# A change to a kernel

A Trainium2 kernel in raw Bass. Each change is traced through the code before it is run; then its result is given, and at the end why.

## The inputs

From the reference program:

~~~python
D_MODEL = 1024
BATCH = 1
SEQ = 256
DEPTH = 2
N_A_LAYERS = DEPTH // 2
N_B_LAYERS = DEPTH - N_A_LAYERS
MIX_W = D_MODEL
MEM_LEN = 256
MEM_HEADS = 4
MEM_HEAD_DIM = 64
MEM_W = MEM_HEADS * MEM_HEAD_DIM
SEQ_MIX_W = MIX_W - MEM_W
HGRN_EXPAND = 128
HGRN_HEADS = SEQ_MIX_W // HGRN_EXPAND
HGRN_DK = HGRN_EXPAND
HGRN_DV = SEQ_MIX_W // HGRN_HEADS
HGRN_CHUNK = 64
SB_HEAD_DIM = 64
SB_HEADS = SEQ_MIX_W // SB_HEAD_DIM
SB_BLOCK = 128
A_IN_W = 4 * SEQ_MIX_W + MEM_W
B_IN_W = SEQ_MIX_W + MEM_W
N_GROUPS = 4
EXPERTS_PER_GROUP = 4
N_EXPERTS = N_GROUPS * EXPERTS_PER_GROUP
TOP_K_IN_GROUP = 2
D_EXPERT = 256
DEEPNORM_ALPHA = (2 * DEPTH) ** 0.25
DEEPNORM_BETA = (8 * DEPTH) ** -0.25
LN_EPS = 1e-5
RMS_EPS = 1e-6
DEPTH_2 = 1
N_MIXERS = 2
N_ATTN_LAYERS = (DEPTH_2 + N_MIXERS - 1) // N_MIXERS
N_SSM_LAYERS = DEPTH_2 // N_MIXERS
ATTN_HEAD_DIM = 64
ATTN_HEADS = D_MODEL // ATTN_HEAD_DIM
Q_BLOCK = 128
SSM_EXPAND = 2
SSM_D_INNER = SSM_EXPAND * D_MODEL
SSM_HEAD_DIM = 64
def setup_inputs(seed=0):
    out = dict(first_inputs(seed))
    for name, value in second_inputs(seed + 1).items():
        if name != "x":
            out[name + "_2"] = value
    return out
def setup_inputs(seed=0):
    import zlib
    import numpy as np
    out = dict(_drawn_inputs(seed))
    spreads = {}
    factors = {'mem': 3.185,
     'a_gnorm': 8.0,
     'w_mem_kv': 3.141,
     'b_group': 8.0,
     'b_router': 8.0,
     'ln_mix_b_2': 2.844,
     'ffn_conv_b_2': 8.0,
     'ln_ffn_b_2': 2.956,
     'ple_b_gate_2': 24.108}
    for name, (base, spread) in spreads.items():
        noise = np.random.default_rng([zlib.crc32(name.encode()), seed]).standard_normal(out[name].shape)
        drawn = base * np.exp(spread * noise) if base else spread * noise
        out[name] = __import__('jax').numpy.asarray(drawn.astype(out[name].dtype))
    for name, factor in factors.items():
        out[name] = (out[name] * factor).astype(out[name].dtype)
    return out
~~~

## The kernel

This version passes the check below. Parts that the changes do not touch are left out, as marked.

~~~python
from contextlib import ExitStack
import concourse.bass as bass
from concourse import mybir
F32 = mybir.dt.float32
F32R = mybir.dt.float32r
I32 = mybir.dt.int32
I8 = mybir.dt.int8
ALU = mybir.AluOpType
ACT = mybir.ActivationFunctionType
AX = mybir.AxisListType.X
P = 128
D = 1024
T = 256
TB = T // P
# ... lines 15 to 21 left out
PAIRS = GROUPS // 2
PER_GROUP = 4
EXPERTS = GROUPS * PER_GROUP
FFN = 2816
FC = FFN // P
ALPHA = 4 ** 0.25
ALPHA_2 = 2 ** 0.25
LN_EPS = 1e-5
RMS_EPS = 1e-6
HG_SCALE = 128 ** -0.5
HD_SCALE = 0.125
NEG = -1e30
HALF = 2048
RING = 4
AHEAD = 3
LEVELS = (64, 32, 16, 8, 4, 2, 1)
STEPS = len(LEVELS) + 2
_sizes = [("A_F", 3), ("A_Q", 3), ("A_IG", 6), ("A_QM", 1), ("MK0", 1), ("MV0", 1),
          ("O0", 4), ("MK1", 1), ("MV1", 1), ("E0", 48), ("B_K", 3), ("B_V", 3), ("B_Q", 3), ("B_QM", 1), ("O1", 4), ("E1", 48),
          ("C_Q", 4), ("C_K", 4), ("C_V", 4), ("O2", 4), ("UP", 22), ("DN", 11), ("PP", 1), ("PG", 4)]
AT = {}
_n = 0
for _name, _k in _sizes:
    AT[_name] = _n
    _n += _k
HALVES = _n
GROUP_ORDER = [("G", 0, 0), ("G", 0, 1), ("G", 1, 0), ("G", 1, 1), ("G", 2, 0), ("G", 2, 1), ("D", 0, 0),
               ("G", 3, 0), ("G", 3, 1), ("D", 1, 0), ("D", 2, 0), ("D", 3, 0)]
G_AT = {0: 0, 1: 2, 2: 4, 3: 7}
D_AT = {0: 6, 1: 9, 2: 10, 3: 11}
PER_G = len(GROUP_ORDER)
UNITS = {}
_order = []
def _unit(name, h, n, banks, who):
    UNITS[name] = (h, n, banks, who)
    _order.append(name)
for _j in range(3):
    _unit(f"A_F{_j}", AT["A_F"] + _j, 1, [_j], "v")
for _j in range(3):
    _unit(f"A_Q{_j}", AT["A_Q"] + _j, 1, [(3 + _j) % 4], "a")
for _j, _w in enumerate("aaa"):
    _unit(f"A_IG{_j}", AT["A_IG"] + 2 * _j, 2, [[2, 3], [0, 1], [2, 3]][_j], _w)
_unit("A_QM", AT["A_QM"], 1, [0], "a")
_unit("MK0", AT["MK0"], 1, [1], "a")
_unit("MV0", AT["MV0"], 1, [2], "a")
_unit("O00", AT["O0"], 2, [0, 1], "v")
_unit("O01", AT["O0"] + 2, 2, [2, 3], "v")
_unit("MK1", AT["MK1"], 1, [4], "a")
_unit("MV1", AT["MV1"], 1, [5], "a")
for _j in range(3):
    _unit(f"B_K{_j}", AT["B_K"] + _j, 1, [_j], "ava"[_j])
_unit("B_V0", AT["B_V"], 2, [0, 1], "av")
_unit("B_V1", AT["B_V"] + 2, 1, [2], "v")
for _j in range(3):
    _unit(f"B_Q{_j}", AT["B_Q"] + _j, 1, [[3, 0, 1][_j]], "ava"[_j])
_unit("B_QM", AT["B_QM"], 1, [2], "v")
_unit("O10", AT["O1"], 2, [0, 1], "v")
_unit("O11", AT["O1"] + 2, 2, [2, 3], "v")
for _j in range(4):
    _unit(f"C_Q{_j}", AT["C_Q"] + _j, 1, [_j], "avav"[_j])
for _j in range(4):
    _unit(f"C_K{_j}", AT["C_K"] + _j, 1, [_j], "avav"[_j])
# ... lines 84 to 92 left out
    last = {}
# ... lines 94 to 97 left out
class Tally:
    def __init__(self, eng, sem):
        self.eng, self.sem, self.n, self.dyn = eng, sem, 0, None
# ... lines 101 to 104 left out
    def settle(self, but=0):
# ... lines 106 to 112 left out
    def leave(self, count):
        assert self.n - self.at == self.per, (self.n - self.at, self.per)
        self.n, self.dyn = self.at + self.per * count, None
def build(nc, a, out, FAST_LIMIT=P):
    ctx = ExitStack()
    with ctx:
# ... lines 119 to 121 left out
        def sem(name):
            if name not in sems:
                sems[name] = ctx.enter_context(nc.semaphore(name))
            return sems[name]
        raw = sb("raw", [P, RING, HALF])
# ... lines 127 to 135 left out
        perm = sb("perm", [P, TB, 2 * P], F32R)
        perm_t = sb("perm_t", [P, 2, T], F32R)
# ... lines 138 to 146 left out
        before = sb("before", [P, P])
# ... lines 148 to 172 left out
        slot_gate = sb("slot_gate", [P, 2, 4])
        arena = sb("arena", [P, 9216])
        psum = ctx.enter_context(nc.psum_tensor("psum", [P, 8, 512], F32))
# ... lines 176 to 193 left out
        hi_split = sem("hi_split")
        lo_split = sem("lo_split")
        half_used = sem("half_used")
# ... lines 197 to 205 left out
        def _(sp):
# ... lines 207 to 230 left out
            def experts(layer):
                nonlocal h
                assert h == AT[f"E{layer}"]
# ... lines 234 to 236 left out
                with sp.Fori(0, GROUPS) as g:
                    for n, (kind, j, half) in enumerate(GROUP_ORDER):
                        sp.wait_ge(lo_split, g * PER_G + (h + n - RING + 1))
# ... lines 240 to 248 left out
                h += GROUPS * PER_G
# ... lines 250 to 311 left out
            assert h == HALVES
# ... lines 313 to 322 left out
        def _(pool):
# ... lines 324 to 337 left out
            def keep(tile, op, fill, base, step, mult, n=P):
                own.did(pool.affine_select(out=tile, in_=tile, compare_op=op, fill=fill, base=base,
# ... lines 340 to 348 left out
            own.did(pool.iota(slot_no[:], pattern=[[1, P]], base=0, channel_multiplier=0,
# ... lines 350 to 352 left out
            for i, L in enumerate(LEVELS):
# ... lines 354 to 356 left out
                own.link(pool.affine_select(out=up, in_=up, compare_op=ALU.is_ge, fill=0.0, base=0,
                                            pattern=[[-2 * L, nb], [0, L]], channel_multiplier=1))
                own.link(pool.affine_select(out=up, in_=up, compare_op=ALU.is_ge, fill=0.0, base=L - 1,
# ... lines 360 to 362 left out
            own.link(pool.affine_select(out=dg, in_=dg, compare_op=ALU.is_equal, fill=0.0, base=0,
# ... lines 364 to 399 left out
        c_rows = perm[:].rearrange("p b t -> p (b t)")[:, 0:384]
# ... lines 401 to 406 left out
        A_HALVES = list(range(AT["A_IG"], AT["O0"]))
        N_STEPS = 3 * STEPS
        def decayed(st):
            p, i = divmod(st, STEPS)
            return (STEPS - 1) * p + min(i + 1, STEPS - 1)
        ends = {UNITS[u][0] + UNITS[u][1] - 1: u for u in _order}
        def mem_work(layer, h):
            return (ar(0, 4, 2, T) if layer == 0 else ar(6656, 2, 2, T))[:, h % 4 if layer == 0 else h % 2, :, :]
        B_UNITS = [("S", 0), ("S", 1), ("M", 0), ("S", 2), ("S", 3), ("M", 1), ("S", 4), ("S", 5)]
        C_UNITS = [("F", p) for p in range(8)]
        SLOTS = 4
        def slot(u):
            return 2 * (u % SLOTS)
        r_log = rt[:, 0:40].rearrange("p (b e) -> p b e", b=2)
        r_g = rt[:, 40:48].rearrange("p (b e) -> p b e", b=2)
        r_eq = rt[:, 48:56]
        r_cum = rt[:, 56:64]
        r_og = rt[:, 64:72].rearrange("p (b e) -> p b e", b=2)
        r_t16 = rt[:, 72:104].rearrange("p (b g e) -> p b g e", b=2, g=4)
        r_e = rt[:, 104:112].rearrange("p (b e) -> p b e", b=2)
        r_o1 = rt[:, 112:120].rearrange("p (b e) -> p b e", b=2)
        r_o2 = rt[:, 120:128].rearrange("p (b e) -> p b e", b=2)
        r_m = rt[:, 128:144].rearrange("p (n b) -> p n b", b=2)
        r_g4 = rt[:, 144:152].rearrange("p (b e) -> p b e", b=2)
        r_gate = rt[:, 160:192].rearrange("p (b g e) -> p b g e", b=2, g=4)
        r_pos = rt[:, 192:204].rearrange("p (n g) -> p n g", g=4)
        r_i4 = rt[:, 208:216].rearrange("p (b e) -> p b e", b=2)
# ... lines 434 to 440 stand in the diff
            return psum[:, 6 + c, :].rearrange("p (k t) -> p k t", t=P)
        def slots_x(v):
            return v.rearrange("p b (k t) -> p (b k) t", t=2 * P)
        def small_parts(part):
            both = [(r_w[:, l, :, part, :], small_w[:, l, :].rearrange("p (k e) -> p k e", k=KC)) for l in range(2)]
            return both + [(f_w[:, :, part, :], small_w[:, 2, 0:128].rearrange("p (k e) -> p k e", k=KC))]
        @block.tensor
        def _(pe):
            def mm(o, l, r, start, stop, skip=False):
                return pe.matmul(o, l, r, start=start, stop=stop, skip_group_check=skip)
            def free(name):
                for u in free_waits(name):
                    for who, s in (("a", drained_a), ("v", drained_v)):
                        if who in UNITS[u][3]:
                            pe.wait_ge(s, drained_by(u, who))
            def passes(hi, lo, whi, wlo):
                return ((hi, whi), (hi, wlo), (lo, whi))
            def fm_half(name, xh, xl, s=None):
                h, _, banks, _ = UNITS[name]
                free(name)
                pe.wait_ge(lo_split, h + 1)
                fm_products(h, banks[0], xh, xl, s)
            def fm_products(h, bank, xh, xl, s=None):
                wh, wl = (w_half(h, w).rearrange("p (k n) -> p k n", k=8) for w in (w_hi, w_lo))
                for c in range(2):
                    for k in range(KC):
                        if s is not None and c == 0 and k % 4 == 0:
# ... lines 468 to 472 left out
                last.then_inc(half_used, 1)
            def tm256(name, xh, xl):
# ... lines 475 to 484 left out
                last.then_inc(half_used, 1)
            def tm_half(h, half, banks, xh, xl):
# ... lines 487 to 494 left out
                last.then_inc(half_used, 1)
# ... lines 496 to 536 left out
            def a_step(st):
# ... lines 538 to 547 left out
                for hh in range(2):
                    if i == len(LEVELS):
                        last = mm(bank[:, P * hh:P * hh + P], x[:, hh, 0:P], x[:, hh, P:T], True, True)
                        continue
# ... lines 552 to 614 left out
            def project(layer, s):
# ... lines 616 to 618 left out
                for j in range(2):
                    tm_tile(f"O{layer}{j}", xt_hi, xt_lo, s)
# ... lines 621 to 635 left out
            def start_sums(c):
                for b in range(TB):
                    for i, x in enumerate((mt_hi, mt_lo)):
                        at = D * b + 512 * c
                        mm(psum[:, 2 * c + b, :], ident_r[:], x[:].rearrange("p k t -> p (k t)")[:, at:at + 512],
                           i == 0, False, skip=True)
            def experts(layer):
                s = {n: sem(f"{n}{layer}") for n in MOE_SEMS}
                base = AT[f"E{layer}"]
                zeros_row = zeros_r[:].rearrange("p (o n) -> p o n", o=1).to_broadcast([P, 4, P])
                small_logits(r_w[:, layer, :, :, :], 20, r_both, 6 + 6 * layer)
                pe.wait_ge(drained_v, drained_by(f"O{layer}1", "v"))
                pe.wait_ge(sem("x_rest"), layer + 1)
                start_sums(0)
                pe.wait_ge(sem("group_ready"), layer + 1)
                og = rt[:, 64:72]
                mm(psum[:, 5, 0:4], before[:], og[:, 0:4], True, True)
                mm(psum[:, 5, 4:8], ones[:], og[:, 0:4], True, False)
                mm(psum[:, 5, 4:8], before[:], og[:, 4:8], False, True)
                mm(psum[:, 5, 8:12], ones[:], og[:, 0:4], True, False)
                mm(psum[:, 5, 8:12], ones[:], og[:, 4:8], False, True).then_inc(sem("counted"), 1)
                start_sums(1)
                pe.wait_ge(sem("placed"), layer + 1)
                load = pe.value_load(load_max[0:1, 0:1], min_val=0, max_val=T)
                def gather(i):
                    pe.wait_ge(s["perm_ready"], i + 1)
                    for q in range(2):
# ... lines 663 to 668 stand in the diff
                        for k in range(4 * r, 4 * r + 4):
                            o = psum[:, 4 + k // 2, T * (k % 2):T * (k % 2) + T]
                            n = 0
                            for b in range(TB):
                                for x in (mt_hi, mt_lo):
                                    xv = x[:].rearrange("p k t -> p (k t)")
                                    last = mm(o, xv[:, D * b + P * k:D * b + P * k + P], perm[:, b, :],
# ... lines 676 to 690 stand in the diff
                        pe.wait_ge(s["y_lo"], of_group(i, q, n + 1, 2))
                        for b in range(TB):
                            for y in (xt_hi, xt_lo):
                                mm(psum[:, 2 * n + b, :], perm_t[:, q, P * b:P * b + P],
                                   y[:, 4 * n:4 * n + 4, P * q:P * q + P], False, False, skip=True)
                def group(i, q, dense):
                    nb = TB if dense else 1
                    e0 = 16 * layer
                    def gu_bank(j, b):
                        return 4 + 2 * (j % 2) + b if dense else 4 + j % 2
                    def gate_up(j):
                        if j >= 2:
                            pe.wait_ge(sem("ht_hi_ready"), of_group(i, q, e0 + j - 1, PER_GROUP))
                            pe.wait_ge(sem("ht_lo_ready"), of_group(i, q, e0 + j - 1, PER_GROUP))
                        for half in range(2):
                            if j == 0 and q == 0 and not dense:
                                pe.wait_ge(s["xg_hi"], i * 2 + (half + 1))
                                pe.wait_ge(s["xg_lo"], i * 2 + (half + 1))
                            h = base + G_AT[j] + half
                            pe.wait_ge(lo_split, of_group(i, q, h + 1, PER_G))
                            wh, wl = (w_half(h, w).rearrange("p (k n) -> p k n", k=4) for w in (w_hi, w_lo))
                            for b in range(nb):
                                for kk in range(4):
                                    k = 4 * half + kk
                                    at = P * b if dense else P * q
                                    ts = slice(at, at + P)
                                    for n, (x, w) in enumerate(passes(xt_hi[:, k, ts], xt_lo[:, k, ts],
# ... lines 718 to 720 left out
                            last.then_inc(half_used, 1)
                    def turn_h(j):
                        pe.wait_ge(sem("h_ready"), of_group(i, q, e0 + j + 1, PER_GROUP))
                        for f in range(2):
                            for b in range(nb):
                                last = pe.transpose(
                                    psum[:, gu_bank(j, 0), P * nb * f + P * b:P * nb * f + P * b + P],
                                    ex_h[:, j % 2, b, P * f:P * f + P], ident[:])
                        last.then_inc(sem("h_turned"), 1)
                    def down(j):
                        pe.wait_ge(sem("ht_hi_ready"), of_group(i, q, e0 + j + 1, PER_GROUP))
                        pe.wait_ge(sem("ht_lo_ready"), of_group(i, q, e0 + j + 1, PER_GROUP))
                        h = base + D_AT[j]
                        pe.wait_ge(lo_split, of_group(i, q, h + 1, PER_G))
                        wh, wl = (w_half(h, w).rearrange("p (k n) -> p k n", k=2) for w in (w_hi, w_lo))
                        for c in range(2):
                            for b in range(nb):
                                for f in range(2):
                                    ts = slice(P * b, P * b + P)
                                    for n, (x, w) in enumerate(passes(
                                            ht_hi[:, j % 2, f, ts], ht_lo[:, j % 2, f, ts],
                                            wh[:, f, 512 * c:512 * c + 512], wl[:, f, 512 * c:512 * c + 512])):
                                        if dense:
                                            last = mm(psum[:, 2 * c + b, :], x, w, False, False, skip=True)
                                        else:
                                            last = mm(psum[:, 6 + c, :], x, w, j == 0 and f == 0 and n == 0,
                                                      j == 3 and f == 1 and n == 2)
                            if c == 0 and j == 3 and not dense:
                                last.then_inc(s["y_sum"], 1)
                        last.then_inc(half_used, 1)
# ... lines 751 to 756 stand in the diff
                    turn_h(1)
                    down(0)
                    gate_up(3)
                    turn_h(2)
                    down(1)
                    turn_h(3)
                    down(2)
                    down(3)
                    if q and not dense:
                        scatter(i, 1)
                with pe.If(load < FAST_LIMIT + 1):
                    with pe.Fori(0, PAIRS) as i:
                        gather(i)
                        for q in range(2):
                            group(i, q, False)
                with pe.Else():
                    with pe.Fori(0, PAIRS) as i:
                        for q in range(2):
                            group(i, q, True)
                for q in range(4):
                    last = mm(psum[:, q, :], zeros_r[:], zeros_row, False, True, skip=True)
                last.then_inc(sem("moe_done"), 1)
            project(0, 4)
            fm_half("MK1", mt_hi, mt_lo)
            tm256("MV1", mt_hi, mt_lo)
            pe.wait_ge(drained_a, drained_by("MV1", "a"))
            turn_normed(6, 0)
# ... lines 784 to 914 left out
            with pe.Fori(0, FC // 4) as i:
                for j in range(2):
                    pe.wait_ge(sem("ff_free"), i * 2 + (j + 1))
                    up_pair(j, AT["UP"] + 2 * j, i)
            pe.wait_ge(sem("ff_free"), 11)
            up_pair(0, AT["UP"] + 20)
            def row_half(h, xh, xl, bank, first, last_one):
# ... lines 922 to 932 left out
                last.then_inc(half_used, 1)
# ... lines 934 to 958 left out
        def _(act):
            own = Tally(act, sem("act_own"))
            done = [0]
            def fn(o, i, f, **kw):
                return act.activation(o, i, f, **kw)
            def round_to(upto):
                while done[0] < min(upto, HALVES):
                    h = done[0]
                    act.wait_ge(raw_in[h % RING], 32 * (h // RING + 1))
                    if h >= RING:
                        act.wait_ge(half_used, h - RING + 1)
                    fn(w_half(h, w_hi), w_half(h, raw), ACT.Copy).then_inc(hi_split, 1)
                    done[0] += 1
            def used(h):
                round_to(h + 1 + AHEAD)
                act.wait_ge(half_used, h + 1)
            def split_set(s, n=4):
                act.wait_ge(tr_done, s + 1)
                dst, c0 = (mt_hi, 4 * (s - 2)) if s in (2, 3) else (mt_hi, 6) if s == 20 else (xt_hi, 4 * (s % 2))
                fn(dst[:, c0:c0 + n, :].rearrange("p k t -> p (k t)"),
                   psum[:, 4 + 2 * (s % 2):4 + 2 * (s % 2) + n // 2, :].rearrange("p b n -> p (b n)"), ACT.Copy)\
                    .then_inc(tr_hi, 1)
            def copy_unit(name, dst, bank, scale=1.0, f=ACT.Copy):
                used(UNITS[name][0] + UNITS[name][1] - 1)
# ... lines 983 to 995 left out
            for v, w in small_parts(0):
                last = fn(v, w, ACT.Copy)
# ... lines 998 to 1000 left out
            for j in range(3):
                used(AT["A_F"] + j)
# ... lines 1003 to 1014 left out
            def a_drain(name):
                if name == "A_IG0":
                    used(UNITS[name][0] + 1)
                    for b in range(TB):
                        last = fn(mixed[:, b, 0:512], psum[:, UNITS[name][2][b], :], ACT.Copy)
                    last.then_inc(drained_a, 1)
                elif name == "A_IG1":
                    used(UNITS[name][0] + 1)
                    for b in range(TB):
                        bank = psum[:, UNITS[name][2][b], :]
                        fn(mixed[:, b, 512:768], bank[:, 0:256], ACT.Copy)
                        last = fn(hg[:, b, 0:256], bank[:, 256:512], ACT.Silu)
                    last.then_inc(drained_a, 1)
                elif name == "A_IG2":
                    used(UNITS[name][0] + 1)
# ... lines 1030 to 1042 left out
            for n, h in enumerate(A_HALVES):
# ... lines 1044 to 1047 left out
                round_to(h + AHEAD)
# ... lines 1049 to 1056 left out
                    last = fn(mem_work(layer, h)[:, b, :], psum[:, bank, T * b:T * b + T], ACT.Exp,
                              bias=peak[:, c:c + 1], accum_out=total[:, c:c + 1])
                last.then_inc(sem("mem_prob"), 1)
            def mem_pt(layer, h, bank):
                act.wait_ge(sem("mem_turned"), 4 * layer + h + 1)
                fn(mem_work(layer, h).rearrange("p m t -> p (m t)"), psum[:, bank, :], ACT.Copy)\
                    .then_inc(sem("mem_pt"), 1)
            for h in range(4):
                mem_exp(0, h, 4 + h)
            for p in range(3):
                act.wait_ge(sem("hg_out"), p + 1)
                fn(sq[:, p, :], psum[:, p, :], ACT.Square).then_inc(sem("squared"), 1)
            for h in range(4):
                mem_pt(0, h, 4 + h)
            def experts(layer):
                base, e0 = AT[f"E{layer}"], 16 * layer
                s = {n: sem(f"{n}{layer}") for n in MOE_SEMS}
                act.wait_ge(ln_done, 4 * layer + 2)
                fn(mt_hi[:].rearrange("p k t -> p (k t)"), x_res[:].rearrange("p b d -> p (b d)"), ACT.Copy)\
                    .then_inc(sem("x_rounded"), 1)
                act.wait_ge(sem("logits_t"), layer + 1)
                fn(logits_t[0:40, :], psum[0:40, 4, 0:T], ACT.Copy).then_inc(sem("logits_copied"), 1)
                act.wait_ge(sem("group_log"), layer + 1)
                fn(rt[:, 40:48], rt[:, 40:48], ACT.Exp).then_inc(sem("group_exp"), 1)
                act.wait_ge(sem("expert_log"), layer + 1)
                fn(rt[:, 104:112], rt[:, 104:112], ACT.Exp).then_inc(sem("expert_exp"), 1)
                act.preload_act_table_set("silu_and_others")
                round_to(base + 3)
# ... lines 1085 to 1100 stand in the diff
                    def rnd(upto):
                        while mark[0] < upto:
                            h = base + mark[0]
                            act.wait_ge(raw_in[h % RING],
                                        of_group(i, q, 32 * (h // RING + 1), 32 * PER_G // RING))
                            act.wait_ge(half_used, of_group(i, q, h - RING + 1, PER_G))
                            fn(w_half(h, w_hi), w_half(h, raw), ACT.Copy).then_inc(hi_split, 1)
                            mark[0] += 1
                    def used_g(n):
                        rnd(n + 1 + AHEAD)
                        act.wait_ge(half_used, of_group(i, q, base + n + 1, PER_G))
                    def gu_bank(j, b):
                        return 4 + 2 * (j % 2) + b if dense else 4 + j % 2
                    def silu(j):
                        used_g(G_AT[j] + 1)
                        if j >= 2:
                            act.wait_ge(sem("h_ready"), of_group(i, q, e0 + j - 1, PER_GROUP))
                        for b in range(nb):
                            last = fn(ex_s[:, j % 2, b, :], psum[:, gu_bank(j, b), 0:256], ACT.Silu)
                        last.then_inc(sem("silu_ready"), 1)
                    def h_round(j):
                        act.wait_ge(sem("h_turned"), of_group(i, q, e0 + j + 1, PER_GROUP))
                        if j >= 2:
                            act.wait_ge(half_used, of_group(i, q, base + D_AT[j - 2] + 1, PER_G))
                        fn(ht_hi[:, j % 2, :, 0:P * nb],
                           psum[:, gu_bank(j, 0), 0:2 * P * nb].rearrange("p (f t) -> p f t", f=2), ACT.Copy)\
                            .then_inc(sem("ht_hi_ready"), 1)
# ... lines 1128 to 1136 left out
                    rnd(PER_G + 2)
                    if not dense:
                        for c in range(2):
                            if c:
                                act.wait_ge(half_used, of_group(i, q, base + 12, PER_G))
                            else:
                                act.wait_ge(s["y_sum"], of_group(i, q, 1, 1))
                            fn(xt_hi[:, 4 * c:4 * c + 4, P * q:P * q + P], y_tile(c), ACT.Copy)\
                                .then_inc(s["y_hi"], 1)
                    rnd(PER_G + 3)
# ... lines 1147 to 1155 left out
                done[0] += GROUPS * PER_G
# ... lines 1157 to 1172 left out
            round_to(AT["B_QM"] + 1 + AHEAD)
# ... lines 1174 to 1222 left out
            fn(c_rows[:, 0:P], psum[:, 6, 0:P], ACT.Copy)
            fn(c_rows[:, P:384], psum[:, 6, 0:T], ACT.Copy).then_inc(sem("c_split"), 1)
# ... lines 1225 to 1237 left out
            def fox_pt(p):
# ... lines 1239 to 1241 left out
                fn(c_pt[:, p % 2, :, :], psum[:, slot(p):slot(p) + 2, 0:384], ACT.Copy).then_inc(sem("fox_pt"), 1)
# ... lines 1243 to 1245 left out
            round_to(AT["UP"] + 3)
            split_set(18)
            split_set(19)
            def ff_pair(j, i=None):
                h = AT["UP"] + 2 * j
                def at(n, per):
                    return n if i is None else i * per + n
                if i is None:
                    used(h)
                else:
                    for hh in (h + 3, ):
                        act.wait_ge(raw_in[hh % RING], at(32 * (hh // RING + 1), 32))
                        act.wait_ge(half_used, at(hh - RING + 1, 4))
                        fn(w_half(hh, w_hi), w_half(hh, raw), ACT.Copy).then_inc(hi_split, 1)
                    act.wait_ge(half_used, at(h + 1, 4))
                for c in range(2):
                    k = 2 * j + c
                    w2, bb = ((conv[:, t, k:k + 1] if i is None else conv[:, t, bass.ds(i * 4 + k, 1)])
# ... lines 1264 to 1267 left out
                if i is None:
                    used(h + 1)
                else:
                    hh = h + 4
                    act.wait_ge(raw_in[hh % RING], at(32 * (hh // RING + 1), 32))
                    act.wait_ge(half_used, at(hh - RING + 1, 4))
                    fn(w_half(hh, w_hi), w_half(hh, raw), ACT.Copy).then_inc(hi_split, 1)
# ... lines 1275 to 1282 left out
            def row_round(j):
                if j >= 4:
                    act.wait_ge(half_used, AT["DN"] + j - 3)
                q = 2 * (j % 4)
                fn(mt_hi[:, q:q + 2, :].rearrange("p k t -> p (k t)"), ff_a[:, 2 * j:2 * j + 2, :]
                   .rearrange("p k t -> p (k t)"), ACT.Copy).then_inc(sem("fa_hi"), 1)
# ... lines 1289 to 1297 left out
            act.wait_ge(half_used, AT["PP"])
            split_set(20, n=2)
            for r in range(4):
                act.wait_ge(sem("last_turned"), r + 1)
                fn(xt_hi[:, 2 * r:2 * r + 2, :].rearrange("p k t -> p (k t)"), psum[:, r % 2, :], ACT.Copy)\
                    .then_inc(sem("last_hi"), 1)
            for j in range(2):
                for b in range(TB):
                    n = 2 * j + b
                    if b == 0:
                        round_to(AT["PG"] + 2 * j + 2 + AHEAD)
# ... lines 1309 to 1311 left out
        def _(dve):
# ... lines 1313 to 1318 left out
            def split_to(upto):
                while done[0] < min(upto, HALVES):
                    h = done[0]
                    if h >= RING:
                        dve.wait_ge(half_used, h - RING + 1)
                    split_half(h, h + 1)
                    done[0] += 1
            def used(h):
                split_to(h + 1 + AHEAD)
                dve.wait_ge(half_used, h + 1)
# ... lines 1329 to 1342 left out
            def copy_unit(name, dst, bank, scale=None):
                used(UNITS[name][0] + UNITS[name][1] - 1)
# ... lines 1345 to 1358 left out
            split_to(3)
# ... lines 1360 to 1369 left out
            for j in range(3):
                used(AT["A_F"] + j)
# ... lines 1372 to 1380 left out
            for j in range(3):
                split_to(AT["A_Q"] + j + 1 + AHEAD)
# ... lines 1383 to 1448 left out
            for n, h in enumerate(A_HALVES):
# ... lines 1450 to 1459 left out
                if h < A_HALVES[-1]:
                    split_to(h + AHEAD)
# ... lines 1462 to 1479 left out
            split_to(AT["O0"] + AHEAD)
# ... lines 1481 to 1506 left out
            def norm(n, alpha, ready, whole=False):
# ... lines 1508 to 1532 left out
                if whole:
                    ready(0)
# ... lines 1535 to 1541 left out
                    gather_stats(1)
                    shift(0)
                    scale(1)
                    shift(1)
                    return
                ready(0)
                add(0, 0)
                add(1, 0)
                own.settle(1)
                measure(0, 0)
                own.settle(1)
                measure(1, 0)
                if n % 2 == 0:
                    dve.nop().then_inc(drained_v, 1)
                ready(1)
                add(0, 1)
                own.settle()
                measure(0, 1)
                add(1, 1)
                own.settle(1)
                gather_stats(0)
                measure(1, 1)
                own.settle()
                if n % 2 == 0:
                    dve.nop().then_inc(drained_v, 1)
                gather_stats(1)
                dve.wait_ge(gain_in, 32 * (n + 1))
                for b in range(TB):
                    scale(b)
                    shift(b)
            def projected(layer):
                return lambda c: used(AT[f"O{layer}"] + 2 * c + 1)
            def summed(ready, value):
                return lambda c: dve.wait_ge(ready, value)
            def first_of(o, x, m):
                own.link(dve.tensor_tensor(r_eq.rearrange("p (b e) -> p b e", b=2), x,
                                           m.rearrange("p (b o) -> p b o", o=1).to_broadcast([P, 2, 4]), ALU.is_equal))
                own.link(dve.tensor_tensor_scan(r_cum, reset4[:], r_eq, 0.0, ALU.mult, ALU.add))
                own.link(dve.scalar_tensor_tensor(o.rearrange("p b e -> p (b e)"), r_cum, 1.0, r_eq,
                                                  ALU.is_equal, ALU.mult))
            def wide(v):
                return v.rearrange("p (b o) -> p b o", o=1).to_broadcast([P, 2, 4])
            def place(layer, pair):
                for b in range(TB):
                    for q in range(2):
                        g = bass.ds(pair * 2 + q, 1) if not isinstance(pair, int) else slice(2 * pair + q, 2 * pair + q + 1)
                        last = dve.tensor_scalar(perm[:, b, P * q:P * q + P], slot_no[:], r_pos[:, b, g], r_og[:, b, g],
                                                 ALU.is_equal, ALU.mult)
                last.then_inc(sem(f"perm_ready{layer}"), 1)
            def route(layer):
                dve.wait_ge(sem("x_rounded"), layer + 1)
                rest(mt_lo[:].rearrange("p k t -> p (k t)"), x_res[:].rearrange("p b d -> p (b d)"),
                     mt_hi[:].rearrange("p k t -> p (k t)")).then_inc(sem("x_rest"), 1)
                dve.wait_ge(sem("logits"), layer + 1)
                dve.wait_ge(small_in, 80)
                own.link(dve.tensor_tensor(r_log, psum[:, 4, 0:40].rearrange("p (b e) -> p b e", b=2),
                                           r_bias[:, layer, :].rearrange("p (o e) -> p o e", o=1)
                                           .to_broadcast([P, 2, 20]), ALU.add))
                own.link(dve.tensor_reduce(r_m[:, 0, :], r_log[:, :, 0:4], AX, ALU.max))
                dve.tensor_tensor(r_g, r_log[:, :, 0:4], wide(r_m[:, 0, :]), ALU.subtract)\
                    .then_inc(sem("group_log"), 1)
                first_of(r_og, r_log[:, :, 0:4], r_m[:, 0, :])
                dve.nop().then_inc(sem("group_ready"), 1)
# ... lines 1605 to 1608 left out
                dve.nop().then_inc(sem("placed"), 1)
                place(layer, 0)
                own.link(dve.tensor_tensor(
                    r_t16, r_log[:, :, 4:20].rearrange("p b (g e) -> p b g e", g=4),
                    r_og.rearrange("p b (g o) -> p b g o", o=1).to_broadcast([P, 2, 4, 4]), ALU.mult))
                own.link(dve.tensor_reduce(r_i4, r_t16.rearrange("p b g e -> p b e g"), AX, ALU.add))
                own.link(dve.tensor_reduce(r_m[:, 4, :], r_i4, AX, ALU.max))
                dve.tensor_tensor(r_e, r_i4, wide(r_m[:, 4, :]), ALU.subtract).then_inc(sem("expert_log"), 1)
                first_of(r_o1, r_i4, r_m[:, 4, :])
                dve.wait_ge(sem("group_exp"), layer + 1)
                own.link(dve.tensor_reduce(r_m[:, 2, :], r_g, AX, ALU.add))
                own.link(dve.reciprocal(r_m[:, 3, :], r_m[:, 2, :]))
                dve.wait_ge(sem("expert_exp"), layer + 1)
                own.link(dve.scalar_tensor_tensor(r_e2, r_o1, -2.0, r_e, ALU.mult, ALU.add))
                own.link(dve.tensor_reduce(r_m[:, 6, :], r_e2, AX, ALU.max))
                first_of(r_o2, r_e2, r_m[:, 6, :])
                own.link(dve.tensor_scalar(r_m[:, 7, :], r_m[:, 6, :], 1.0, None, ALU.add))
                own.link(dve.reciprocal(r_m[:, 7, :], r_m[:, 7, :]))
                own.did(dve.scalar_tensor_tensor(r_m[:, 7, :], r_m[:, 7, :], 1.0 / ALPHA, r_m[:, 3, :],
                                                 ALU.mult, ALU.mult))
                own.link(dve.tensor_tensor(r_o1, r_o1, r_o2, ALU.add))
                own.link(dve.tensor_tensor(r_g4, r_e, r_o1, ALU.mult))
                own.link(dve.tensor_tensor(r_g4, r_g4, wide(r_m[:, 7, :]), ALU.mult))
                own.link(dve.tensor_tensor(
                    r_gate, r_g4.rearrange("p b (o e) -> p b o e", o=1).to_broadcast([P, 2, 4, 4]),
                    r_og.rearrange("p b (g o) -> p b g o", o=1).to_broadcast([P, 2, 4, 4]), ALU.mult))
                dve.nop().then_inc(sem("gated"), 1)
# ... lines 1636 to 1642 stand in the diff
                        dve.wait_ge(s["xg_hi"], i * 2 + (r + 1))
                        rest(xt_lo[:, 4 * r:4 * r + 4, :], slots_x(psum[:, 4 + 2 * r:6 + 2 * r, :]),
# ... lines 1645 to 1651 stand in the diff
                            dve.wait_ge(half_used, of_group(i, q, h - RING + 1, PER_G))
                            split_half(h, of_group(i, q, h + 1, PER_G))
                            mark[0] += 1
                    def used_g(n):
                        spl(n + 1 + AHEAD)
                        dve.wait_ge(half_used, of_group(i, q, base + n + 1, PER_G))
                    def gu_bank(j, b):
                        return 4 + 2 * (j % 2) + b if dense else 4 + j % 2
                    def hidden(j):
                        used_g(G_AT[j] + 1)
                        dve.wait_ge(sem("silu_ready"), of_group(i, q, e0 + j + 1, PER_GROUP))
                        if j >= 2:
                            dve.wait_ge(sem("h_turned"), of_group(i, q, e0 + j - 1, PER_GROUP))
                        for b in range(nb):
                            gate = (r_gate[:, b, bass.ds(i * 2 + q, 1), j:j + 1].rearrange("p a e -> p (a e)")
                                    if dense else slot_gate[:, q, j:j + 1])
                            last = dve.scalar_tensor_tensor(ex_h[:, j % 2, b, :], psum[:, gu_bank(j, b), 256:512],
                                                            gate, ex_s[:, j % 2, b, :], ALU.mult, ALU.mult)
                        last.then_inc(sem("h_ready"), 1)
                    def h_rest(j):
                        dve.wait_ge(sem("ht_hi_ready"), of_group(i, q, e0 + j + 1, PER_GROUP))
                        rest(ht_lo[:, j % 2, :, 0:P * nb],
                             psum[:, gu_bank(j, 0), 0:2 * P * nb].rearrange("p (f t) -> p f t", f=2),
                             ht_hi[:, j % 2, :, 0:P * nb]).then_inc(sem("ht_lo_ready"), 1)
                    hidden(0)
                    hidden(1)
                    h_rest(0)
                    hidden(2)
                    h_rest(1)
                    hidden(3)
                    if q and not dense:
                        place(layer, PAIRS - 1 - i)
# ... lines 1684 to 1696 stand in the diff
                        for q in range(2):
                            group(i, q, False)
                with dve.Else():
                    with dve.Fori(0, PAIRS) as i:
                        for q in range(2):
                            group(i, q, True)
                done[0] += GROUPS * PER_G
            split_set(4)
            split_set(5)
            norm(0, ALPHA, projected(0))
            split_set(6)
            split_set(7)
            route(0)
            experts(0)
            norm(1, ALPHA, summed(sem("moe_done"), 1), whole=True)
            split_set(8)
            split_set(9)
            copy_unit("B_K1", pair(b_k, 1), 1)
            copy_unit("B_V0", mixed[:, 1, 0:512], 1)
            used(UNITS["B_V1"][0])
            dve.tensor_copy(mixed[:, :, 512:768], psum[:, 2, :].rearrange("p (b n) -> p b n", b=2))\
                .then_inc(drained_v, 1)
            copy_unit("B_Q1", pair(b_q, 1), 0, HD_SCALE)
            copy_unit("B_QM", b_qm[:].rearrange("p c t -> p (c t)"), 2, HD_SCALE)
            def maxima(u):
                kind, p = B_UNITS[u]
                if kind == "M":
# ... lines 1724 to 1827 left out
            split_to(AT["UP"] + 3)
            def ff_pair(j, i=None):
                h = AT["UP"] + 2 * j
                def at(n, per):
                    return n if i is None else i * per + n
                if i is None:
                    split_to(h + 1 + AHEAD)
                else:
                    hh = h + 3
                    dve.wait_ge(half_used, at(hh - RING + 1, 4))
                    split_half(hh, at(hh + 1, 4))
                dve.wait_ge(sem("ff_mid"), at(j + 1, 2))
                for lag, tap in ((1, 1), (2, 0)):
                    for c in range(2):
                        k = 2 * j + c
                        w = conv[:, tap, k:k + 1] if i is None else conv[:, tap, bass.ds(i * 4 + k, 1)]
# ... lines 1844 to 1851 left out
                if i is None:
                    split_to(h + 2 + AHEAD)
                    dve.wait_ge(half_used, h + 2)
                else:
                    hh = h + 4
                    dve.wait_ge(half_used, at(hh - RING + 1, 4))
                    split_half(hh, at(hh + 1, 4))
                    dve.wait_ge(half_used, at(h + 2, 4))
                dve.wait_ge(sem("ff_gelu"), at(j + 1, 2))
                fa = ff_a[:, 2 * j:2 * j + 2, :] if i is None else ff_a[:, bass.ds(i * 4 + 2 * j, 2), :]
# ... lines 1862 to 1882 left out
            for j in range(FC // 2):
                split_to(AT["DN"] + j + 4)
# ... lines 1885 to 1887 left out
            split_to(AT["PP"] + 1)
            norm(5, ALPHA_2, summed(half_used, AT["DN"] + 11))
# ... lines 1890 to 1894 left out
            for j in range(2):
                used(AT["PG"] + 2 * j + 1)
# ... lines 1897 to 1937 left out
~~~

## The check

Each version is built for the chip and then run in the instruction-level simulator with its race detector on. The run must end, and the outputs must be finite and agree with the reference within bounds. A version can fail by a data race, a semaphore race, a deadlock, NaN or inf, wrong values, a read of memory that it has not written, or a refusal by the build. The simulator fills memory that was never written with NaN and refuses most reads of bytes that still belong to an earlier tile.

## Change 1, to the kernel above

~~~diff
--- before.py
+++ after.py
@@ -434,7 +434,7 @@
         r_e2 = rt[:, 216:224].rearrange("p (b e) -> p b e", b=2)
         r_mx = rt[:, 224:225]
         MOE_SEMS = ("perm_ready", "turned_perm", "perm_out", "gathered", "xg_hi", "xg_lo", "y_sum", "y_hi",
-                    "y_lo")
+                    "y_lo", "slot_gates", "gates_out")
         def of_group(i, q, n, per):
             return i * (2 * per) + (q * per + n)
         def y_tile(c):
@@ -663,6 +663,7 @@
                         for b in range(TB):
                             last = pe.transpose(psum[:, 6, T * q + P * b:T * q + P * b + P],
                                                 perm[:, b, P * q:P * q + P].bitcast(F32), ident[:])
+                    last.then_inc(s["turned_perm"], 1)
                     for r in range(2):
                         if r:
                             pe.wait_ge(s["perm_out"], i + 1)
@@ -676,15 +677,15 @@
                                               n == 0, n == 3)
                                     n += 1
                         last.then_inc(s["gathered"], 1)
-                        if r:
-                            continue
-                        pe.wait_ge(sem("gated"), layer + 1)
-                        for q in range(2):
-                            for b in range(TB):
-                                last = mm(psum[:, 7, 4 * q:4 * q + 4], perm[:, b, P * q:P * q + P].bitcast(F32),
-                                          r_gate[:, b, bass.ds(i * 2 + q, 1), :].rearrange("p a e -> p (a e)"),
-                                          b == 0, b == 1)
-                        last.then_inc(s["turned_perm"], 1)
+                    pe.wait_ge(sem("gated"), layer + 1)
+                    pe.wait_ge(s["xg_hi"], i * 2 + 1)
+                    pe.wait_ge(s["xg_lo"], i * 2 + 1)
+                    for q in range(2):
+                        for b in range(TB):
+                            last = mm(psum[:, 5, 4 * q:4 * q + 4], perm[:, b, P * q:P * q + P].bitcast(F32),
+                                      r_gate[:, b, bass.ds(i * 2 + q, 1), :].rearrange("p a e -> p (a e)"),
+                                      b == 0, b == 1)
+                    last.then_inc(s["slot_gates"], 1)
                 def scatter(i, q):
                     for n in range(2):
                         pe.wait_ge(s["y_hi"], of_group(i, q, n + 1, 2))
@@ -751,6 +752,8 @@
                     gate_up(0)
                     if q and not dense:
                         scatter(i, 0)
+                    if q == 0 and not dense:
+                        pe.wait_ge(s["gates_out"], i + 1)
                     gate_up(1)
                     turn_h(0)
                     gate_up(2)
@@ -1085,16 +1088,15 @@
                 act.wait_ge(sem("placed"), layer + 1)
                 load = act.value_load(load_max[0:1, 0:1], min_val=0, max_val=T)
                 def gather(i):
+                    act.wait_ge(s["turned_perm"], i + 1)
+                    fn(perm_t[:].rearrange("p q t -> p (q t)"), psum[:, 6, :], ACT.Copy).then_inc(s["perm_out"], 1)
                     for r in range(2):
                         act.wait_ge(s["gathered"], i * 2 + (r + 1))
                         fn(xt_hi[:, 4 * r:4 * r + 4, :], slots_x(psum[:, 4 + 2 * r:6 + 2 * r, :]), ACT.Copy)\
                             .then_inc(s["xg_hi"], 1)
-                        if r:
-                            continue
-                        act.wait_ge(s["turned_perm"], i + 1)
-                        fn(slot_gate[:].rearrange("p q e -> p (q e)"), psum[:, 7, 0:8], ACT.Copy)
-                        fn(perm_t[:].rearrange("p q t -> p (q t)"), psum[:, 6, :], ACT.Copy)\
-                            .then_inc(s["perm_out"], 1)
+                    act.wait_ge(s["slot_gates"], i + 1)
+                    fn(slot_gate[:].rearrange("p q e -> p (q e)"), psum[:, 5, 0:8], ACT.Copy)\
+                        .then_inc(s["gates_out"], 1)
                 def group(i, q, dense):
                     nb = TB if dense else 1
                     mark = [3]
@@ -1636,7 +1638,7 @@
             def experts(layer):
                 base, e0 = AT[f"E{layer}"], 16 * layer
                 s = {n: sem(f"{n}{layer}") for n in MOE_SEMS}
-                split_to(base + 3)
+                split_to(base + 1)
                 load = dve.value_load(load_max[0:1, 0:1], min_val=0, max_val=T)
                 def gather(i):
                     for r in range(2):
@@ -1645,7 +1647,7 @@
                              xt_hi[:, 4 * r:4 * r + 4, :]).then_inc(s["xg_lo"], 1)
                 def group(i, q, dense):
                     nb = TB if dense else 1
-                    mark = [3]
+                    mark = [3 if q else 1]
                     def spl(upto):
                         while mark[0] < upto:
                             h = base + mark[0]
@@ -1684,13 +1686,14 @@
                     h_rest(2)
                     spl(12)
                     h_rest(3)
-                    spl(PER_G + 2)
+                    spl(PER_G + (1 if q else 2))
                     if not dense:
                         for c in range(2):
                             dve.wait_ge(s["y_hi"], of_group(i, q, c + 1, 2))
                             rest(xt_lo[:, 4 * c:4 * c + 4, P * q:P * q + P], y_tile(c),
                                  xt_hi[:, 4 * c:4 * c + 4, P * q:P * q + P]).then_inc(s["y_lo"], 1)
-                    spl(PER_G + 3)
+                    spl(PER_G + (1 if q else 3))
+                    assert mark[0] == PER_G + (1 if q else 3)
                 with dve.If(load < FAST_LIMIT + 1):
                     with dve.Fori(0, PAIRS) as i:
                         gather(i)
~~~

### Trace

1. Hunks in order.
 - `MOE_SEMS` gains `slot_gates` and `gates_out`, one of each per layer.
 - PE `gather`: `turned_perm` is raised right after the transposes into bank 6. The gate matmuls move from bank 7 to bank 5, columns 0:8, after waits on `gated`, `xg_hi`, `xg_lo`, and raise `slot_gates`.
 - PE `group`: a wait on `gates_out` before `gate_up(1)` when q is 0 and the path is sparse.
 - ACT `gather`: the `perm_t` copy comes first; the `slot_gate` copy comes last, from bank 5, raising `gates_out`.
 - DVE `experts`: `split_to(base + 1)` replaces `base + 3`.
 - DVE `group`: `mark` starts at 1 for q = 0 and 3 for q = 1; q = 1 ends at `PER_G + 1`; an assert is added.

2. Can the early `perm_t` copy overtake a reader? At i=1, ACT waits `turned_perm` >= 2, raised by a PE transpose that follows `scatter(0, 1)`, the last reader of `perm_t`. The Trainium skill's TensorE page says matmuls start and complete in program order, so the reader is finished. Bank 6 at that point held y tile 0; `scatter` waited `y_hi` and `y_lo` for both tiles, so both engines had left banks 6 and 7.

3. Does the r=1 gather overwrite bank 6 too soon? It writes banks 4 + k//2 = 6 and 7, after `pe.wait_ge(s["perm_out"], i + 1)`. ACT raises that on the copy itself. Bank 7 no longer holds gates. Ordered.

4. Does the new use of bank 5 collide? Gather r=0 fills banks 4 and 5. ACT reads them and raises `xg_hi`; DVE reads them and raises `xg_lo`. PE waits for both at i*2+1, that is 1 at i=0 and 3 at i=1, before the gate matmuls. The r=1 evacuations touch banks 6 and 7. `gate_up(0)` writes bank 4, and `gate_up(1)`, the next writer of bank 5, waits `gates_out` >= i+1. The two column groups open one after the other, so the second start clears bits but not finished data. No conflict.

5. Is `slot_gate` complete before use? `hidden(0)` on DVE waits `silu_ready`, raised by a later ACT instruction on a strict FIFO queue. The rewrite at i=1 follows `turned_perm` 2, which follows `perm_ready` 2, which DVE raises in `place` after `hidden(3)` of q=1. `perm` itself is rewritten there only after DVE waited `half_used` from matmuls later than the gate matmuls.

6. Is there a wait cycle among the three engines? PE gates need xg r=0. ACT produces that before it waits for `gathered` r=1, already issued. DVE needs `xg_hi` only. ACT then waits `slot_gates`, which PE raises without needing ACT again. `gate_up(0)` half 1 needs `lo_split` base+2, which DVE supplies in `hidden(0)` through `used_g(1)`, `spl(5)`. Half base+1 there waits for `half_used` base-2, already reached. No cycle.

7. DVE marks, taking the precondition "base+1 halves are split" as true. q=0 splits offsets 1 to 14 and ends at 15. q=1 starts at mark 3, which is offset 15, and runs to mark 13, offset 24. The next pair starts with mark 1, offset 25. `hidden(3)` reaches `spl(8 + 1 + 3)` = 12, so the assert sees 13 and 15. The loop is self-consistent.

8. Is the precondition true at each entry? `split_to` only loops `while done[0] < min(upto, HALVES)`; it cannot go back. Layer 0: `projected(0)` calls `used(AT["O0"] + 3)`, hence `split_to(O0 + 3 + 1 + 3)` = O0+7. The sizes list has O0 of 4, MK1 of 1, MV1 of 1, then E0, so base = O0+6 and O0+7 = base+1. Entry count base+1, mark 1: exact.

9. Layer 1: the list has `("O1", 4), ("E1", 48)` adjacent, so base = O1+4. The same helper, `projected(1)`, gives `used(O1 + 3)`, `split_to(O1 + 7)` = base+3. The call for layer 1 lies in left-out lines, but the helper is written by layer, and units O10 and O11 are owned by "v". With it, `done[0]` is base+3 on entry, and `split_to(base + 1)` does nothing. The old `split_to(base + 3)` with mark 3 absorbed both layers; the new pair fits only layer 0.

10. Follow layer 1, i=0, q=0. `lo_split` already stands at base+3. `mark` is 1, so `spl(5)` splits h = base+1 and base+2 a second time. The waits are `half_used` >= base-2 and base-1, and presumably `hi_split` from the passed count; all are long met. Each `split_half` reads a `raw` and `w_hi` slot, writes a `w_lo` slot and raises `lo_split`.

11. What holds the raw slots? SP waits `lo_split` >= h+n-RING+1: for half base+5, n=5, that is base+2, already met by the first split. So the DMA into raw slot (base+5)%4, the same slot as base+1, may start while DVE reads that slot for the second split. Base+6 against base+2 is alike, with `lo_split` base+3. Nothing orders DVE's second read against that DMA.

12. What holds `w_lo`? PE `gate_up(0)` half 1 waits `lo_split` >= base+2, already met, and reads `w_lo` of base+1, while DVE rewrites that slot with no wait on that matmul. DVE's only guard is `half_used` for the half four earlier. A second unordered pair, and possibly changed contents, since raw may hold base+5.

13. Afterwards `lo_split` runs two ahead of the work: PE would read halves before their split, and SP would overwrite raw halves not yet split. At the end `done[0]` becomes base+99 while the last real split is base+96, so two later halves are skipped. Wrong values would follow, but the detector meets the unordered accesses first.

14. Weighing. The bank 5 gate rearrangement holds. The fault is the DVE entry count for layer 1: two halves split again with raw slots and `w_lo` slots already released. The forecast is a data race at the start of the second expert layer; wrong values rank next. The residual doubt is the left-out call that splits ahead before layer 1.

Verdict before the run: it fails with a data race (chance of passing: 7 in 100).

### Result

The version failed with a data race.

~~~text
RaceCondition: Single-core race (core 0)
READ(raw) without proper synchronization with prior op WRITE(raw) that updates raw_in0 to 720, but this READ only waited on raw_in0 >= 704. The prior op is SDMA packets on HWDGE queue of SP (qSPDynamicHW) engines 0,1,2,3,4,5,6,7,8,9,10,11,12,13,14,15 (#184 on engine 0).
Prior Instruction I-326 :  SP DMACopy out=[dt.float32@raw_set:[[8192, 128], [512, 4], [1, 256]], R64[SP_bcreg0_lo:SP_bcreg0_hi]] in=[dt.float32@in_w_gate_set:R[SP_tmp_324][[256, 128], [32768, 4], [1, 256]], R64[SP_bcreg0_lo:SP_bcreg0_hi]] queue=qSPDynamicHW mode=Copy oob_is_err=True cce_op=AluOpType.bypass single_packet=False ant_dge_precooked=True  update:S[raw_in0]+=16
Current Instruction I-9990 : DVE TensorTensor wait:S[hi_split]>=R[DVE_tmp_9987] out=[dt.float32r@w_lo_set:[[8192, 128], [1, 2048]]] in=[dt.float32@raw_set:[[8192, 128], [1, 2048]], dt.float32@w_hi_set:[[8192, 128], [1, 2048]]] op=AluOpType.subtract  update:S[lo_split]++1
~~~

## Trying a fix

Step 11 found it: E1 starts at 83, so raw_in0 >= 704 belongs to half 84 (base+1), split twice, and the write towards 720 belongs to half 88 (base+5). A repair must open `mark` at the `done[0]` each layer really has, and close each pair there.

~~~diff
--- before.py
+++ after.py
@@ -1640,4 +1640,6 @@
                 s = {n: sem(f"{n}{layer}") for n in MOE_SEMS}
                 split_to(base + 1)
+                lead = done[0] - base
+                assert 1 <= lead <= 3, lead
                 load = dve.value_load(load_max[0:1, 0:1], min_val=0, max_val=T)
                 def gather(i):
@@ -1648,5 +1650,5 @@
                 def group(i, q, dense):
                     nb = TB if dense else 1
-                    mark = [3 if q else 1]
+                    mark = [3 if q else lead]
                     def spl(upto):
                         while mark[0] < upto:
@@ -1687,5 +1689,5 @@
                     spl(12)
                     h_rest(3)
-                    spl(PER_G + (1 if q else 2))
+                    spl(PER_G + (min(lead, 2) if q else 2))
                     if not dense:
                         for c in range(2):
@@ -1693,6 +1695,6 @@
                             rest(xt_lo[:, 4 * c:4 * c + 4, P * q:P * q + P], y_tile(c),
                                  xt_hi[:, 4 * c:4 * c + 4, P * q:P * q + P]).then_inc(s["y_lo"], 1)
-                    spl(PER_G + (1 if q else 3))
-                    assert mark[0] == PER_G + (1 if q else 3)
+                    spl(PER_G + (lead if q else 3))
+                    assert mark[0] == PER_G + (lead if q else 3)
                 with dve.If(load < FAST_LIMIT + 1):
                     with dve.Fori(0, PAIRS) as i:
~~~

Layer 0 keeps `lead` 1, which ran without a report. Layer 1 likely gets 3, the old marks, so no half is split twice; each pair splits 24 halves and `done[0]` grows by 48 from the true count. The risks are a split call in a left-out line that makes `lead` exceed 3, caught by the assert, and a hidden fault after the second expert layer starts. Both look small, so a pass is expected. Chance of passing: 91 in 100.

The patched version passed the check.

The run confirms the four edits together in the simulator; the patched version was not run on a chip. It does not show `lead` for layer 1: the value 3 rests on a left-out call, and the try says likely. The patch cures the fault, since `lead` follows `done[0]`. It gives up the later splitting in layer 1 if `lead` is 3 there, and keeps it in layer 0. The gate move stays whole.

## Why change 1 failed

The deciding rule is in the code: the starting mark must equal `done[0]` minus base, because `split_to` cannot go back. The kernel before the change met it in both layers with `split_to(base + 3)` and mark 3.

A chip would be harmed: nothing orders that read against the DMA, so half 88's raw data minus half 84's high part can reach the `w_lo` that PE uses (not run).

The trace in hindsight. Steps 8 to 11 decided it.

Step 13 is false in "`done[0]` becomes base+99 while the last real split is base+96". Each `E` entry has 48 halves, so it becomes base+51 and the last split is base+48. The two skipped halves, base+49 and base+50, stand.

Step 9 rested on a left-out layer 1 call of `projected`; the result bears out that half base+1 was already split, since SP issues the DMA of half base+5 only after `lo_split` has reached base+2. Step 10's `hi_split` wait was presumed and appears in the message.

Step 12's `w_lo` overlap is likely but not named by the message. The patched version starts each layer's mark at its own count, so it lacks that fault and the drift. The bank 5 gate rearrangement remains there and passed in the simulator.

To carry over. When a change alters the starting count of a prefetch loop that several layers share, compute the count already reached on entry for each layer and start the loop at that count, because a "split up to" helper never moves back.
